# A change to a kernel

A Trainium2 kernel in raw Bass for eight cores. Each change is traced through the code before it is run; then its result is given, and at the end why.

## The inputs

From the reference program:

~~~python
D_MODEL = 1024
BATCH = 1
SEQ = 1024
DEPTH = 1
N_MEM = 256
MLSTM_HEADS = 4
MLSTM_HEAD_DIM = D_MODEL // 8
SB_HEADS = 4
SB_HEAD_DIM = D_MODEL // 16
MEM_HEADS = 4
MEM_HEAD_DIM = D_MODEL // 16
D_MLSTM = MLSTM_HEADS * MLSTM_HEAD_DIM
D_SB = SB_HEADS * SB_HEAD_DIM
D_MEMX = MEM_HEADS * MEM_HEAD_DIM
D_MIX = D_MLSTM + D_SB + D_MEMX
CONV_WIDTH = 4
CHUNK = 128
Q_BLOCK = 128
EPS = 1e-6
SPLIT_SIZES = (D_MLSTM,) * 5 + (MLSTM_HEADS, MLSTM_HEADS) + (D_SB,) * 4 + (D_MEMX,) * 2
D_IN = sum(SPLIT_SIZES)
kernel_name = "hybrid_mlstm_stickbreak_memxattn_layer"
_drawn_inputs = setup_inputs
def setup_inputs(seed: int = 0) -> dict:
    key = jax.random.key(seed)
    ks = jax.random.split(key, 16)
    f32 = jnp.float32
    nrm = lambda k, s: jax.random.normal(k, s, f32)
    return {
        "x": nrm(ks[0], (BATCH, SEQ, D_MODEL)),
        "mem": nrm(ks[1], (BATCH, N_MEM, D_MODEL)),
        "g_pre": 1.0 + 0.05 * nrm(ks[2], (D_MODEL,)),
        "w_in": nrm(ks[3], (D_MODEL, D_IN)) * D_MODEL ** -0.5,
        "conv_w": nrm(ks[4], (CONV_WIDTH, 2 * D_MLSTM)) * CONV_WIDTH ** -0.5,
        "conv_b": 0.01 * nrm(ks[5], (2 * D_MLSTM,)),
        "i_bias": 0.1 * nrm(ks[6], (MLSTM_HEADS,)),
        "f_bias": jnp.linspace(3.0, 6.0, MLSTM_HEADS, dtype=f32) + 0.1 * nrm(ks[7], (MLSTM_HEADS,)),
        "g_mlstm_head": 1.0 + 0.05 * nrm(ks[8], (D_MLSTM,)),
        "g_sb_head": 1.0 + 0.05 * nrm(ks[9], (D_SB,)),
        "g_mem_head": 1.0 + 0.05 * nrm(ks[10], (D_MEMX,)),
        "g_mem": 1.0 + 0.05 * nrm(ks[11], (D_MODEL,)),
        "w_mem_kv": nrm(ks[12], (D_MODEL, 2 * D_MEMX)) * D_MODEL ** -0.5,
        "w_out": nrm(ks[13], (D_MIX, D_MODEL)) * D_MIX ** -0.5,
        "g_post": 1.0 + 0.05 * nrm(ks[14], (D_MODEL,)),
    }
def setup_inputs(seed=0):
    import zlib
    import numpy as np
    out = dict(_drawn_inputs(seed))
    spreads = {}
    factors = {'conv_b': 21.575,
     'i_bias': 200.0,
     'g_mlstm_head': 15.199,
     'g_sb_head': 4.649,
     'g_mem_head': 4.639,
     'g_mem': 3.259}
    for name, (base, spread) in spreads.items():
        noise = np.random.default_rng([zlib.crc32(name.encode()), seed]).standard_normal(out[name].shape)
        drawn = base * np.exp(spread * noise) if base else spread * noise
        out[name] = __import__('jax').numpy.asarray(drawn.astype(out[name].dtype))
    for name, factor in factors.items():
        out[name] = (out[name] * factor).astype(out[name].dtype)
    return out
~~~

## The kernel

This version passes the check below. Parts that the changes do not touch are left out, as marked.

~~~python
from contextlib import ExitStack
import concourse.bass as bass
from concourse import mybir
ALU = mybir.AluOpType
ACT = mybir.ActivationFunctionType
AX_X = mybir.AxisListType.X
F32 = mybir.dt.float32
F32R = mybir.dt.float32r
BF16 = mybir.dt.bfloat16
NCORES = 8
P = 128
S = 1024
D = 1024
KT = D // P
NT = S // P
OWN = NT - 1
PRIOR = S - P
HALF = 512
NM = 256
H = 4
DH = 128
DA = 64
CW = 4
VW = DH + 1
# ... lines 25 to 31 left out
PW = 256
GW = 2 * H
VSW = PW + GW
HOME = {"k_s": "S0", "mem_k": "S1", "mem_v": "S2", "v_s": "T", "k_m0": "S1", "q_s": "S2", "q_c": "S0", "q_m0": "S2",
        "v_m0": "S0", "k_m1": "S1", "q_m1": "S2", "z_c": "K", "z_s": "T", "v_m1": "S0", "o_m0": "S2", "z_m0": "K",
        "o_m1": "T", "z_m1": "S1", "out2": "S2", "out3": "K", "out0": "H0", "out1": "H1"}
PANELS = list(HOME)
PANEL_COL = {"k_s": C_KS, "q_s": C_QS, "q_c": C_QC, "k_m0": C_KM, "k_m1": C_KM + PW, "q_m0": C_QM, "q_m1": C_QM + PW,
             "z_s": C_ZS, "z_c": C_ZC, "v_m0": C_VM, "v_m1": C_VM + PW, "o_m0": C_OM, "o_m1": C_OM + PW,
             "z_m0": C_ZM, "z_m1": C_ZM + PW}
IN_PANELS = list(PANEL_COL)
# ... lines 43 to 64 stand in the diff
LOW = 2 * KT
WEIGHTS_STAY = [(0, i, k) for k in range(KT) for i in range(2)] + [(1, 0, k) for k in range(KT)]
WEIGHTS_MOVE = [(i, 0, k) for k in range(KT) for i in range(2)] + [(0, 1, k) for k in range(KT)]
# ... lines 68 to 70 left out
def hybrid_block(nc, x, x_t, gate_in, mem, mem_t, params, w_in, w_vs, w_mem, w_out, g_post, out):
    with ExitStack() as ctx:
        def sem(name):
            return ctx.enter_context(nc.semaphore(name))
        at = {"next": -(-nc.sbuf_base // 64) * 64}
        size = {F32: 4, F32R: 4, BF16: 2}
        def region(nbytes):
            base = at["next"]
            at["next"] = base + -(-nbytes // 64) * 64
            assert at["next"] <= nc.sbuf_top, (at["next"], nc.sbuf_top)
# ... lines 81 to 113 left out
        def w_part(name, i):
            home = home_of(name)
            if home[0] == "H":
                n = int(home[1])
                return ht[:, i, :, PW * n:PW * n + PW]
            return (w_hi_of, w_lo_of)[i][home][:, :, :]
        def w_raw(name):
            home = home_of(name)
            if home[0] == "H":
                n = int(home[1])
                return x_raw[:, :, PW * n:PW * n + PW]
            return w_raw_of[home][:, :, :]
        mt = place(again(r_kst), "mt", [P, 2, KT, NM], F32R)
        m_raw = place(again(r_kst, KT * NM * 4), "m_raw", [P, KT, NM])
        k_stack = place(again(r_kst), "k_stack", [P, H, S], F32R)
# ... lines 129 to 133 left out
        k_s = place(again(r_k, 2 * S * 4), "k_s", [P, 2, S])
        ks_low = place(again(r_k, 2 * S * 4), "ks_low", [P, 2, S], F32R)
        q = again(r_k)
        yt_sc = [place(q, f"yt_sc_{part}", [P, H, P], F32R) for part in ("hi", "lo")]
# ... lines 138 to 141 left out
        v_s = place(again(r_v[1]), "v_s", [P, NT, H * DA])
# ... lines 143 to 146 left out
        rs_bc = place(again(r_bc), "rs_bc", [P, S])
# ... lines 148 to 154 left out
        k_c = place(r_c, "k_c", [P, 2, NM])
        v_c = place(r_c, "v_c", [P, 2, H * DA])
# ... lines 157 to 167 left out
        rm_bc = place(q, "rm_bc", [P, NM])
# ... lines 169 to 178 left out
        q_c = place(q, "q_c", [P, 2, P])
# ... lines 180 to 192 left out
        ident = place(r_c, "ident", [P, P])
# ... lines 194 to 203 left out
        rsx = place(r_c, "rsx", [P, NT + 2])
# ... lines 205 to 214 left out
        ps = ctx.enter_context(nc.psum_tensor("ps", [P, 8 * HALF], F32))
        def bank(b, n=HALF, off=0, parts=P):
            return ps[0:parts, b * HALF + off:b * HALF + off + n]
        s_par, s_gate, s_end, s_result, s_mt, s_mem = (sem(n) for n in (
            "s_par", "s_gate", "s_end", "s_result", "s_mt", "s_mem"))
        s_ks = [sem(f"s_ks{i}") for i in range(KT // 2)]
        s_xt = [sem(f"s_xt{i}") for i in range(KT)]
        s_x = [sem(f"s_x{i}") for i in range(3)]
        s_raw = {home: sem(f"s_raw_{home}") for home in ("S0", "S1", "S2", "T", "K", "H0", "H1", "H2")}
        ident_ready, consts_ready, warm_ready = sem("ident_ready"), sem("consts_ready"), sem("warm_ready")
        ks_hi, ks_lo, hi_done, lo_done, m_hi, m_lo = (sem(n) for n in (
            "ks_hi", "ks_lo", "hi_done", "lo_done", "m_hi", "m_lo"))
        sq_act, sq_dve, means_ready, factors_ready, bc_done, bc_ready = (sem(n) for n in (
            "sq_act", "sq_dve", "means_ready", "factors_ready", "bc_done", "bc_ready"))
        norms_ready = sem("norms_ready")
        kc_copied, ks_copied, kc_scaled, ks_scaled, ks_high, ks_lowed = (sem(n) for n in (
# ... lines 231 to 237 stand in the diff
            "fabs_ready", "fsoft", "lf_ready", "sums_done", "gm_ready", "gmt_done", "mrow_ready"))
        ct_done, cols_log, cols_ready, dm_masked, d_ready = (sem(n) for n in (
            "ct_done", "cols_log", "cols_ready", "dm_masked", "d_ready"))
        mem_scores_done, mx_ready, p_ready = sem("mem_scores_done"), sem("mx_ready"), sem("p_ready")
        p_turned, pct_ready, mem_sums_done = (sem(n) for n in ("p_turned", "pct_ready", "mem_sums_done"))
        z_done, k_ready, b_ready, a_ready, t_done, t_copied, av_done, os_ready = (sem(n) for n in (
            "z_done", "k_ready", "b_ready", "a_ready", "t_done", "t_copied", "av_done", "os_ready"))
        cv_scaled, cv_first, cv_sum, cv_sig, cv_out = (sem(n) for n in (
            "cv_scaled", "cv_first", "cv_sum", "cv_sig", "cv_out"))
        zsc_sig, y_sc = sem("zsc_sig"), sem("y_sc")
        ones_set = sem("ones_set")
        v_ready = [sem(f"v_ready{p}") for p in range(2)]
        kt_done, kw_ready, kv_done = sem("kt_done"), sem("kw_ready"), sem("kv_done")
        st_done, sd_ready, n_done, ns_first, cst_ready, inter_done, ns_done = (sem(n) for n in (
            "st_done", "sd_ready", "n_done", "ns_first", "cst_ready", "inter_done", "ns_done"))
        oz_sig, z_gated, g_done, y_m = (sem(n) for n in ("oz_sig", "z_gated", "g_done", "y_m"))
        yt_done, yt_high, yt_low = sem("yt_done"), sem("yt_high"), sem("yt_low")
        out_squared, res_ready = sem("out_squared"), sem("res_ready")
        self_act, self_dve, self_pool = sem("self_act"), sem("self_dve"), sem("self_pool")
        class Chain:
            def __init__(self, eng, s):
                self.eng, self.s, self.n = eng, s, 0
            def __call__(self, ins):
                ins.then_inc(self.s, 1)
# ... lines 262 to 271 left out
        def head_part(t, h):
            return t[DA * (h % 2):DA * (h % 2) + DA]
# ... lines 274 to 280 left out
        def _(sp):
# ... lines 282 to 284 left out
            def panel(name, after=()):
# ... lines 286 to 292 left out
                sp.dma_start(w_raw(name), src).then_inc(s_raw[HOME[name]], 16)
            for n in range(KT // 2):
                ks = slice(2 * n, 2 * n + 2)
                sp.dma_start(x_raw[:, ks, 0:HALF], x_t[0][:, ks, :]).then_inc(s_xt[n], 16)
            fetched.append("k_s")
            for n in range(KT // 2):
                ks = slice(2 * n, 2 * n + 2)
                sp.dma_start(x_raw[:, ks, HALF:S], x_t[1][:, ks, :]).then_inc(s_xt[KT // 2 + n], 16)
# ... lines 301 to 315 left out
            for h in range(H):
                sp.wait_ge(ks_lowed, h + 1)
                sp.dma_start(head_part(k_stack, h + 1)[:, h, :].bitcast(F32),
                             head_part(ks_low, h)[:, h // 2, :].bitcast(F32)).then_inc(ks_moved[h], 16)
# ... lines 320 to 348 left out
        def _(pool):
            chain = Chain(pool, self_pool)
            chain(pool.memset(ident[:, :], 0.0))
            pool.affine_select(out=ident[:, :], in_=ident[:, :], compare_op=ALU.not_equal, fill=1.0, base=0,
# ... lines 353 to 364 left out
            pool.affine_select(out=tri[:, 1, :], in_=tri[:, 1, :], compare_op=ALU.is_ge, fill=0.0, base=0,
                               pattern=[[1, P]], channel_multiplier=-1)
            pool.affine_select(out=maskb[:, :], in_=maskb[:, :], compare_op=ALU.is_gt, fill=NEG, base=0,
# ... lines 368 to 423 stand in the diff
                    pe.wait_ge(*release_of(before[-1]))
                return BANK[name]
            def product(dst, stat, move, passes, panel, first=0, end=3 * KT):
                for n in range(first, end):
                    i, j, k = passes[n]
                    if n == 0 and panel != "k_s":
                        wait_high(panel)
                    if n == LOW and panel != "k_s":
# ... lines 432 to 434 left out
            def features(name, panel, a, tok, first=0, end=3 * KT, src=htp):
                if first == 0:
                    open_group(name)
                last = product(bank(BANK[name], tok.stop - tok.start),
# ... lines 439 to 443 left out
            def tokens(name, panels, t, src=htp):
                open_group(name)
                for a, panel in enumerate(panels):
                    n = VSW if panel == "v_s" else PW
                    last = product(bank(BANK[name], n, PW * a), lambda i, k: src[i][:, k, P * t:P * t + P],
                                   lambda j, k: w_part(panel, j)[:, k, 0:n], WEIGHTS_MOVE, panel)
                last.then_inc(pj_done, 1)
# ... lines 451 to 461 left out
            for half in range(2):
                tok = slice(HALF * half, HALF * half + HALF)
                for n in range(KT // 2):
# ... lines 465 to 470 left out
                    if n:
                        if half == 0:
                            pe.wait_ge(ks_lo, n)
                        for a in range(2):
                            features(f"k_s{half}{a}", "k_s", a, tok, LOW + 2 * n - 2, LOW + 2 * n)
                if half == 0:
                    pe.wait_ge(ks_lo, KT // 2)
                for a in range(2):
                    features(f"k_s{half}{a}", "k_s", a, tok, LOW + KT - 2)
            pe.wait_ge(m_lo, KT)
            for n in range(2):
                features(f"mem_k{n}", "mem_k", n, slice(0, NM), src=mtp)
            for t in range(2):
                tokens(f"mem_v{t}", ("mem_v",), t, mtp)
            for t in range(NT):
                tokens(f"v_s{t}", ("v_s",), t)
# ... lines 487 to 494 stand in the diff
                pe.wait_ge(consts_ready, 1)
                pe.matmul(bank(7, OWN * H, H), tri[:, 0, :], lf[:, 0:OWN, :], start=True, stop=False,
                          skip_group_check=True)
                pe.matmul(bank(7, OWN * H), ones[:, :], lf_behind[:, :, :], start=False, stop=False,
                          skip_group_check=True)
                pe.matmul(bank(7, H, NT * H), tri[:, 1, :], lf[:, OWN, :], start=False, stop=True,
                          skip_group_check=True).then_inc(sums_done, 1)
            def key_part(a, half, part):
                features(f"k_m{a}{half}", f"k_m{a // 2}", a % 2, slice(HALF * half, HALF * half + HALF), KT * part,
                         KT * part + KT)
            def queries_turned():
                pe.wait_ge(qt_ready, 1)
                pe.wait_ge(bc_ready, 2)
                for m in range(2):
                    pe.transpose(bank(4, P, P * m), sq[:, P * m:P * m + P], ident[:, :])
                for h in range(H):
                    last = pe.transpose(bank(5, P, P * h), q_twice[:, h, :, :].rearrange("p a e -> p (a e)"),
                                        ident[:, :])
                last.then_inc(qt_done, 1)
            def maxima_turned():
                pe.wait_ge(gm_ready, 1)
                pe.transpose(bank(7, P, 0, H), gm[:, :], ident[:, :])
                pe.transpose(bank(7, P, P, H), la[:, OWN, :], ident[:, :]).then_inc(gmt_done, 1)
# ... lines 518 to 524 left out
            def sb_scores(h):
                if h == 0:
                    pe.wait_ge(p_ready, 1)
                else:
                    pe.wait_ge(k_ready, h)
                    pe.wait_ge(b_ready, h)
                pe.wait_ge(ks_high, h + 1)
                pe.wait_ge(ks_moved[h], 16)
                k = k_stack[:, h, :]
                for n in range(2):
                    keys = slice(HALF * n, HALF * n + HALF)
                    pe.matmul(bank(4 + n), q_hi[:, h, :], k[:, keys], start=True, stop=False)
                    pe.matmul(bank(4 + n), head_part(qs_lo, h)[:, h, :], head_part(k, h)[:, keys], start=False,
                              stop=(n == 0))
                pe.matmul(bank(5, P, HALF - P), identb[:, :], maskb[:, :], start=False, stop=True).then_inc(z_done, 1)
# ... lines 540 to 569 left out
            def mem_scores():
                pe.wait_ge(q_ready, 2)
                pe.wait_ge(q_low, 1)
                pe.wait_ge(kc_scaled, 1)
                for h in range(H):
                    last = pe.matmul(bank(4 + h % 2, NM, NM * (h // 2)), head_part(q_c, h)[:, h // 2, :],
                                     head_part(k_c, h)[:, h // 2, :], start=True, stop=True)
                last.then_inc(mem_scores_done, 1)
            def mem_turn(part):
                if part == 0:
                    pe.wait_ge(p_ready, 1)
                    pe.wait_ge(cols_log, 1)
                else:
                    pe.wait_ge(pct_ready, 1)
                for i in range(H):
                    c = P * (H * part + i)
                    last = pe.transpose(bank(6, P, P * i), pc[:, c:c + P], ident[:, :])
                last.then_inc(p_turned, 1)
# ... lines 588 to 651 left out
            def turn_sc():
                pe.wait_ge(y_sc, 1)
                for m in range(H):
                    last = pe.transpose(bank(6, P, P * m), gates[:, HALF + P * m:HALF + P * m + P], ident[:, :])
                last.then_inc(yt_done, 1)
            def turn_m(p):
# ... lines 658 to 662 left out
                    pe.wait_ge(sd_ready, 2)
                for n in range(2):
# ... lines 665 to 684 stand in the diff
            key_part(1, 0, 1)
            mem_values()
# ... lines 687 to 691 left out
            sb_scores(2)
# ... lines 693 to 698 left out
            sb_scores(3)
# ... lines 700 to 738 left out
            tokens("z_sc", ("z_s", "z_c"), OWN)
            inter(0)
            for half in range(2):
                for part in range(3):
# ... lines 743 to 750 stand in the diff
            values(1, 3)
            turn_keys(1, 1)
# ... lines 753 to 764 left out
            open_group("oz1")
# ... lines 766 to 771 left out
            tokens_of(1, "z_m1", 0, 3 * KT).then_inc(pj_done, 1)
            def y_part(k, i):
                return yt_sc[i][:, k - H, :] if k >= H else yt_m[k // 2][i][:, k % 2, :]
            def output_b(ks, first, last_of_all):
                for k in ks:
                    for n, (i, j) in enumerate(PASSES):
                        for a, panel in enumerate(("out2", "out3")):
                            ins = pe.matmul(bank(BANK["out_b"], PW, PW * a), y_part(k, i), w_part(panel, j)[:, k, :],
# ... lines 780 to 783 left out
            def output_a(ks, first, last_of_all):
                for k in ks:
                    for n, (i, j) in enumerate(PASSES):
                        ins = pe.matmul(bank(BANK["out_a"]), y_part(k, i), htp[j][:, k, 0:HALF],
# ... lines 788 to 794 left out
            wait_low("out1")
            output_a(early, True, False)
            open_group("out_b")
            wait_low("out3")
# ... lines 799 to 806 left out
        def _(act):
            chain = Chain(act, self_act)
            def func(dst, src, f, **kwargs):
                return act.activation(dst, src, f, **kwargs)
            act.dma_start(w_raw("k_s")[:, 0:2, :], w_in[IN_PANELS.index("k_s")][:, 0:2, :]).then_inc(s_ks[0], 16)
            act.dma_start(pt[:, :], params).then_inc(s_par, 16)
            for n in range(1, KT // 2):
                ks = slice(2 * n, 2 * n + 2)
                act.dma_start(w_raw("k_s")[:, ks, :], w_in[IN_PANELS.index("k_s")][:, ks, :]).then_inc(s_ks[n], 16)
# ... lines 816 to 822 stand in the diff
                func(w_part(name, 0), w_raw(name), ACT.Copy).then_inc(w_hi, 1)
            def x_high(half, n):
                tok = slice(HALF * half, HALF * half + HALF)
                act.wait_ge(s_xt[KT // 2 * half + n], 16)
                for k in (2 * n, 2 * n + 1):
                    func(ht[:, 0, k, tok], x_raw[:, k, tok], ACT.Copy, scale=pt[:, PT_GPRE + k:PT_GPRE + k + 1]
                         ).then_inc(hi_done, 1)
            def copy_group(name, dst, n, copied, count):
                act.wait_ge(pj_done, G[name] + 1)
                func(dst, bank(BANK[name], n), ACT.Copy).then_inc(copied, 1)
                act.wait_ge(copied, count)
                act.sem_inc(bank_free[BANK[name]], 1)
            def squares(src, t):
                chain(func(ps[:, 4 * HALF:6 * HALF], src, ACT.Square, accum_out=ssx[:, t:t + 1]))
                act.sem_inc(sq_act, 1)
            act.wait_ge(s_par, 16)
            for n in range(KT // 2):
                act.wait_ge(s_ks[n], 16)
                ks = slice(2 * n, 2 * n + 2)
                func(w_part("k_s", 0)[:, ks, :], w_raw("k_s")[:, ks, :], ACT.Copy).then_inc(ks_hi, 1)
# ... lines 843 to 863 left out
            squares(mraw[:, 0, :], NT)
            for n in range(2):
                copy_group(f"mem_v{n}", v_c[:, n, :], NM, kc_copied, n + 3)
# ... lines 867 to 870 left out
            chain(func(rsx[:, :], rsx[:, :], ACT.Ln))
            func(rsx[:, :], rsx[:, :], ACT.Exp, scale=-0.5).then_inc(factors_ready, 1)
            high("k_m0")
            high("q_s")
            high("q_c")
# ... lines 876 to 887 stand in the diff
            for i in range(2):
                func(q_twice[:, :, i, :], bank(b, PW).rearrange("p (h e) -> p h e", h=H), ACT.Copy, scale=own_rs)
            func(sq[:, 0:PW], bank(b, PW, PW), ACT.Copy, scale=own_rs).then_inc(qt_ready, 1)
# ... lines 891 to 893 left out
            func(q_hi[:, :, :].rearrange("p m t -> p (m t)"), bank(5), ACT.Copy).then_inc(q_ready, 1)
            func(q_c[:, :, :].rearrange("p m t -> p (m t)"), bank(4, PW), ACT.Copy).then_inc(q_ready, 1)
            high("q_m0")
            act.wait_ge(mx_ready, 1)
            for h in range(H):
                at_max = 2 * (h % 2) + h // 2
                c = func(pc[:, NM * h:NM * h + NM], bank(4 + h % 2, NM, NM * (h // 2)), ACT.Exp,
                         bias=nmx[:, at_max:at_max + 1], scale=DA ** -0.5, accum_out=sums[:, h:h + 1])
            c.then_inc(p_ready, 1)
            act.wait_ge(cols_log, 1)
            func(cols[:, 0:NT + 1, :], cols[:, 0:NT + 1, :], ACT.Exp).then_inc(cols_ready, 1)
# ... lines 905 to 909 left out
            def conv_first(kind, a):
                src, first, dst, c = conv_tile(kind, a)
                act.wait_ge(cv_scaled, conv_no(kind, a))
                func(dst, src[:, first:], ACT.Identity, bias=pt[:, PT_CB + c:PT_CB + c + 1],
                     scale=pt[:, PT_CW + 3 * KT + c:PT_CW + 3 * KT + c + 1]).then_inc(cv_first, 1)
            def conv_sigmoid(kind, a):
                src, first, dst, c = conv_tile(kind, a)
                act.wait_ge(cv_sum, conv_no(kind, a))
                func(src[:, first:], dst, ACT.Sigmoid).then_inc(cv_sig, 1)
            z = ps[:, 4 * HALF:6 * HALF]
            def sb_keep(h):
# ... lines 921 to 923 left out
                func(keep_of(h)[:, :], z, ACT.Sigmoid, scale=-(DA ** -0.5)).then_inc(k_ready, 1)
            def sb_beta(h):
                if h:
                    act.wait_ge(t_done, 2 * h)
                func(beta[:, :], z, ACT.Sigmoid, scale=DA ** -0.5).then_inc(b_ready, 1)
            def copy_values(p, n, t):
                name = f"v_m{p}_{t}"
                act.wait_ge(pj_done, G[name] + 1)
                func(v_m[p][:, t, :, 0:DH], bank(BANK[name], PW).rearrange("p (h e) -> p h e", h=2), ACT.Copy,
                     scale=rsx[:, t:t + 1]).then_inc(v_ready[p], 1)
                act.wait_ge(v_ready[p], n + 1)
                act.sem_inc(bank_free[BANK[name]], 1)
            def turned_shares(part):
                act.wait_ge(p_turned, part + 1)
                func(pc_t[:, HALF * part:HALF * part + HALF], bank(6), ACT.Copy).then_inc(pct_ready, 1)
# ... lines 939 to 973 left out
            conv_sigmoid("k", 1)
            high("q_m1")
            for n, t in enumerate(V_ORDER[4:6]):
                copy_values(0, n + 4, t)
            high("z_c")
            high("z_s")
            for n, t in enumerate(V_ORDER[6:]):
                copy_values(0, n + 6, t)
            high("v_m1")
            conv_first("q", 2)
            conv_first("q", 3)
            conv_sigmoid("q", 2)
            conv_sigmoid("q", 3)
            high("o_m0")
            conv_first("k", 2)
# ... lines 989 to 1021 stand in the diff
            act.wait_ge(pj_done, G["out_b"] + 1)
            func(bank(4), bank(BANK["out_b"]), ACT.Square, accum_out=sso[:, 0:1]).then_inc(out_squared, 1)
            act.wait_ge(pj_done, G["out_a"] + 1)
            func(bank(5), bank(BANK["out_a"]), ACT.Square, accum_out=sso[:, 1:2]).then_inc(out_squared, 1)
# ... lines 1026 to 1030 left out
        def _(dve):
            chain = Chain(dve, self_dve)
            def squares(src, t):
                chain(dve.scalar_tensor_tensor(out=ps[:, 6 * HALF:8 * HALF], in0=src, scalar=1.0, in1=src, op0=ALU.mult,
                                               op1=ALU.mult, accum_out=ssx[:, t:t + 1]))
                dve.sem_inc(sq_dve, 1)
            def x_low(half, n):
                tok = slice(HALF * half, HALF * half + HALF)
                for k in (2 * n, 2 * n + 1):
                    dve.wait_ge(hi_done, KT * half + k + 1)
                    dve.scalar_tensor_tensor(out=ht[:, 1, k, tok], in0=x_raw[:, k, tok],
                                             scalar=pt[:, PT_GPRE + k:PT_GPRE + k + 1],
                                             in1=ht[:, 0, k, tok].bitcast(F32), op0=ALU.mult, op1=ALU.subtract
# ... lines 1044 to 1054 stand in the diff
                dve.wait_ge(ks_hi, n + 1)
                ks = slice(2 * n, 2 * n + 2)
                dve.tensor_tensor(w_part("k_s", 1)[:, ks, :], w_raw("k_s")[:, ks, :],
                                  w_part("k_s", 0)[:, ks, :].bitcast(F32), ALU.subtract).then_inc(ks_lo, 1)
            for n in range(KT // 2):
                x_low(1, n)
            low("mem_k")
            for k in range(KT):
                dve.wait_ge(m_hi, k + 1)
                dve.scalar_tensor_tensor(out=mt[:, 1, k, :], in0=m_raw[:, k, :],
                                         scalar=pt[:, PT_GMEM + k:PT_GMEM + k + 1], in1=mt[:, 0, k, :].bitcast(F32),
                                         op0=ALU.mult, op1=ALU.subtract).then_inc(m_lo, 1)
            low("mem_v")
# ... lines 1068 to 1073 stand in the diff
            squares(xr_67[:, 1, :], 7)
            dve.wait_ge(s_mem, 16)
            squares(mraw[:, 1, :], NT + 1)
# ... lines 1077 to 1080 left out
            dve.tensor_scalar(rsx[:, :], ssx[:, :], 1.0 / D, EPS, ALU.mult, ALU.add).then_inc(means_ready, 1)
            dve.wait_ge(factors_ready, 1)
            def low_part_of_keys(h):
# ... lines 1084 to 1097 stand in the diff
            chain(dve.tensor_tensor(gt[:, :, :], gt[:, :, :], gbias.unsqueeze(1).broadcast_to([P, NT, 2 * H]), ALU.add))
# ... lines 1099 to 1104 stand in the diff
            dve.wait_ge(fsoft, 1)
            chain(dve.scalar_tensor_tensor(out=lf[:, :, :], in0=f_pre, scalar=0.0, in1=fabs[:, :, :], op0=ALU.min,
                                           op1=ALU.subtract))
            chain(dve.tensor_tensor(lf[:, :, :], lf[:, :, :], per_head(ok), ALU.mult))
            dve.wait_ge(consts_ready, 1)
            for h in range(H):
# ... lines 1111 to 1118 stand in the diff
            chain(dve.tensor_reduce(gm[:, :], prior.rearrange("p t h -> p h t"), AX_X, ALU.max))
# ... lines 1120 to 1127 stand in the diff
            dve.wait_ge(gmt_done, 1)
            chain(dve.tensor_reduce(mp[:, :], bank(7, P, 0, H), AX_X, ALU.max))
            chain(dve.tensor_tensor_scan(mrow[:, 0, :], ones[0:H, :], bank(7, P, P, H), NEG, ALU.mult, ALU.max))
            chain(dve.tensor_scalar(mrow[:, 0, :], mrow[:, 0, :], mp[:, :], None, ALU.max))
            dve.tensor_scalar(mdiag[:, :], ident[0:H, 0:H], mp[:, :], None, ALU.mult)
            dve.tensor_scalar(mrow[:, 1, :], mrow[:, 0, :], -1.0, None, ALU.mult).then_inc(mrow_ready, 1)
            dve.wait_ge(mem_scores_done, 1)
            chain(dve.tensor_reduce(mx[:, :], ps[:, 4 * HALF:6 * HALF].rearrange("p (h m) -> p h m", h=H), AX_X,
                                    ALU.max))
            dve.tensor_scalar(nmx[:, :], mx[:, :], -(DA ** -0.5), None, ALU.mult).then_inc(mx_ready, 1)
            dve.wait_ge(ct_done, 1)
            chain(dve.tensor_copy(mm[:, :, :].rearrange("p a h -> p (a h)"), bank(6, 2 * H)))
            dve.tensor_tensor(cols[:, 0:OWN, :], prior, mm[:, 0, :].unsqueeze(1).broadcast_to([P, OWN, H]),
                              ALU.subtract)
            dve.tensor_tensor(cols[:, OWN, :], mm[:, 0, :], mm[:, 1, :], ALU.subtract)
            dve.scalar_tensor_tensor(out=cols[:, NT, :], in0=bcol[:, :], scalar=-1.0, in1=mm[:, 1, :], op0=ALU.mult,
                                     op1=ALU.subtract)
            dve.tensor_copy(cols[:, NT + 1, :], la[:, OWN, :]).then_inc(cols_log, 1)
            dve.tensor_tensor(dm[:, :, :], bank(7).rearrange("p (h t) -> p h t", h=H),
                              maskd[:, :].unsqueeze(1).broadcast_to([P, H, P]), ALU.add).then_inc(dm_masked, 1)
            def conv_scale(kind, a):
                src = conv_tile(kind, a)[0]
                if kind == "q":
# ... lines 1151 to 1155 left out
                    dve.tensor_tensor(src, src, rs_bc[:, PRIOR - HALO:S], ALU.mult).then_inc(cv_scaled, 1)
                else:
                    b = BANK[f"k_m{a}0"]
                    dve.wait_ge(pj_done, G[f"k_m{a}1"] + 1)
                    dve.tensor_tensor(src, ps[:, b * HALF:b * HALF + S], rs_bc[:, :], ALU.mult).then_inc(cv_scaled, 1)
# ... lines 1161 to 1163 left out
            def conv_taps(kind, a):
# ... lines 1165 to 1167 left out
                for j in (2, 1, 0):
# ... lines 1169 to 1171 left out
                    ins = dve.scalar_tensor_tensor(out=o, in0=src[:, max(first - back, 0):width - back], scalar=w,
# ... lines 1173 to 1175 left out
                ins.then_inc(cv_sum, 1)
# ... lines 1177 to 1181 left out
            def sb_scan(h):
                keep = keep_of(h)
                dve.wait_ge(k_ready, h + 1)
                chain(dve.tensor_tensor_scan(keep[:, S - 1::-1], keep[:, S - 1::-1], keep[:, S - 1::-1], 1.0, ALU.mult,
                                             ALU.bypass))
            def sb_share(h):
                dve.wait_ge(b_ready, h + 1)
                dve.tensor_tensor(beta[:, 0:S - 1], beta[:, 0:S - 1], keep_of(h)[:, 1:S], ALU.mult
                                  ).then_inc(a_ready, 1)
            def sb_turned(h, part):
                dve.wait_ge(t_done, 2 * h + part + 1)
# ... lines 1193 to 1207 stand in the diff
            sb_turned(1, 1)
            sb_share(2)
            conv_scale("q", 1)
            conv_taps("k", 0)
            sb_turned(2, 0)
            sb_scan(3)
            sb_turned(2, 1)
            conv_scale("k", 1)
            sb_share(3)
            conv_taps("q", 0)
# ... lines 1218 to 1223 stand in the diff
            dve.tensor_copy(os_[:, :, :].rearrange("p h e -> p (h e)"), bank(7)).then_inc(os_ready, 1)
            dve.memset(v_m[0][:, :, :, DH:VW], 1.0).then_inc(ones_set, 1)
            conv_gate("q", 0)
# ... lines 1227 to 1234 left out
            chain(dve.tensor_scalar(ss8[:, :], ss8[:, :], 1.0 / DA, EPS, ALU.mult, ALU.add))
            dve.wait_ge(cv_out, conv_no("k", 1))
            def weighted_keys(p, r):
                n = len(ROUNDS) * p + r
                dve.wait_ge(kt_done, n + 1)
                if n >= 2:
                    dve.wait_ge(kv_done, n - 1)
                tiles = ROUNDS[r]
                w = cols[:, tiles[0]:tiles[-1] + 1, 2 * p:2 * p + 2]
                m = len(tiles)
                dve.tensor_tensor(kw[:, r % 2, 0:2 * m, :].rearrange("p (t h) e -> p t h e", h=2),
                                  bank(4, 2 * m * P).rearrange("p (t h e) -> p t h e", h=2, e=P),
                                  w.unsqueeze(3).broadcast_to([P, m, 2, P]), ALU.mult).then_inc(kw_ready, 1)
# ... lines 1248 to 1262 left out
            def pair_sums(p):
                hs = slice(2 * p, 2 * p + 2)
                dve.wait_ge(inter_done, p + 1)
                for n in range(2):
                    h = 2 * p + n
                    ins = dve.scalar_tensor_tensor(out=ns[:, h, :], in0=bank(7, VW, VW * n),
                                                   scalar=cols[:, OWN, h:h + 1], in1=ns[:, h, :], op0=ALU.mult,
                                                   op1=ALU.add)
                ins.then_inc(ns_done, 1)
# ... lines 1272 to 1296 left out
            def pair_out(p):
                for n in range(2):
                    h = 2 * p + n
                    ins = dve.scalar_tensor_tensor(out=gates[:, P * h:P * h + P], in0=ns[:, h, 0:DH],
                                                   scalar=cf4[:, h:h + 1], in1=sq[:, P * h:P * h + P], op0=ALU.mult,
                                                   op1=ALU.mult)
                ins.then_inc(y_m, 1)
            def turned_low(n, dst, width, first):
                dve.wait_ge(yt_high, n)
                for m in range(width // P):
                    ins = dve.scalar_tensor_tensor(out=dst[1][:, m, :], in0=bank(6, P, P * m),
# ... lines 1308 to 1313 stand in the diff
            conv_scale("q", 2)
            conv_scale("q", 3)
            weighted_keys(0, 2)
# ... lines 1317 to 1322 stand in the diff
            conv_gate("q", 3)
# ... lines 1324 to 1329 stand in the diff
                                           in1=gates[:, HALF:D], op0=ALU.mult, op1=ALU.mult))
            dve.sem_inc(bank_free[BANK["z_sc"]], 1)
            pair_sums(0)
            conv_gate("k", 2)
            dve.wait_ge(norms_ready, 1)
            chain(dve.tensor_tensor(cf8[:, :], ss8[:, :], r8[:, :], ALU.mult))
            chain(dve.tensor_tensor(os_[:, :, :], os_[:, :, :], cf8[:, :].unsqueeze(2).broadcast_to([P, 2 * H, DA]),
                                    ALU.mult))
# ... lines 1338 to 1357 stand in the diff
            gate_pair(1)
            pair_factors(1)
            pair_out(1)
            turned_low(3, yt_m[1], PW, 2)
# ... lines 1362 to 1364 left out
            for n, (name, first) in enumerate((("out_b", HALF), ("out_a", 0))):
                dve.wait_ge(out_squared, n + 1)
                chain(dve.tensor_tensor(result[:, first:first + HALF], bank(BANK[name]), gpost[:, first:first + HALF],
                                        ALU.mult))
            dve.wait_ge(norms_ready, 3)
            for half in range(2):
                cs = slice(HALF * half, HALF * half + HALF)
                dve.scalar_tensor_tensor(out=result[:, cs], in0=result[:, cs], scalar=rso[:, :], in1=x_own[:, cs],
                                         op0=ALU.mult, op1=ALU.add).then_inc(res_ready, 1)
def kernel(**inputs):
# ... lines 1375 to 1412 left out
    args = [nc.dram_tensor(n, maps[0][n].shape, f32, kind="ExternalInput").ap() for n in names]
    args.append(nc.dram_tensor("out", (P, D), f32, kind="ExternalOutput").ap())
# ... lines 1415 to 1417 left out
~~~

## The check

Each version is built for the chip and then run in the instruction-level simulator with its race detector on. The run must end, and the outputs must be finite and agree with the reference within bounds. A version can fail by a data race, a semaphore race, a deadlock, NaN or inf, wrong values, a read of memory that it has not written, or a refusal by the build. The simulator fills memory that was never written with NaN and refuses most reads of bytes that still belong to an earlier tile.

## Change 1, to the kernel above

~~~diff
--- before.py
+++ after.py
@@ -43,22 +43,17 @@
 LAST_USE = {"k_s": "k_s11", "mem_k": "mem_k1", "mem_v": "mem_v1", "v_s": "v_s7", "k_m0": "k_m11", "q_s": "q_sc", "q_c": "q_sc",
             "q_m0": "q_m1", "v_m0": "v_m0_6", "k_m1": "k_m31", "q_m1": "q_m3", "z_s": "z_sc", "z_c": "z_sc",
             "o_m0": "oz0", "z_m0": "oz0"}
-HI_ORDER = ["mem_k", "mem_v", "v_s", "k_m0", "q_s", "q_c", "q_m0", "v_m0", "k_m1", "q_m1", "z_c", "z_s", "v_m1",
-            "o_m0", "z_m0", "o_m1", "z_m1", "out2", "out3", "out0", "out1"]
-LOW_POOL = ["v_s", "k_m0", "q_c", "q_m0", "v_m0", "k_m1", "q_m1", "z_c", "z_s", "v_m1", "o_m0", "z_m0", "o_m1",
-            "z_m1", "out2", "out0", "out1"]
-LOW_DVE = ["mem_k", "mem_v", "q_s", "out3"]
-PIECE = 2
+SPLIT = ["mem_k", "mem_v", "v_s", "k_m0", "q_s", "q_c", "q_m0", "v_m0", "k_m1", "q_m1", "z_c", "z_s", "v_m1",
+         "o_m0", "z_m0", "o_m1", "z_m1", "out2", "out3", "out0", "out1"]
 BANK = {"k_s00": 0, "k_s01": 1, "k_s10": 2, "k_s11": 3, "mem_k0": 0, "mem_k1": 1, "mem_v0": 2, "mem_v1": 3}
 BANK |= {f"v_s{t}": t % 4 for t in range(NT)}
 BANK |= {"q_sc": 0, "k_m00": 2, "k_m01": 3, "k_m10": 0, "q_m0": 2, "q_m1": 3, "k_m11": 1}
 V_ORDER = [OWN] + list(range(OWN))
 BANK |= {f"v_m0_{t}": (n + 2) % 4 for n, t in enumerate(V_ORDER)}
 BANK |= {"q_m2": 0, "q_m3": 1, "k_m20": 2, "k_m21": 3, "z_sc": 0, "k_m30": 2, "k_m31": 3}
-BANK |= {f"v_m1_{t}": (1, 0)[n] for n, t in enumerate(V_ORDER[:2])}
-BANK |= {"oz0": 1}
-BANK |= {f"v_m1_{t}": (2, 3, 0)[n % 3] for n, t in enumerate(V_ORDER[2:])}
-BANK |= {"oz1": 1, "out_b": 3, "out_a": 2}
+BANK |= {f"v_m1_{OWN}": 1, "oz0": 0}
+BANK |= {f"v_m1_{t}": (1, 2, 3)[t % 3] for t in range(OWN)}
+BANK |= {"oz1": 0, "out_b": 3, "out_a": 2}
 GROUPS = list(BANK)
 G = {name: n for n, name in enumerate(GROUPS)}
 WARM_UP = 10
@@ -231,7 +226,7 @@
             "kc_copied", "ks_copied", "kc_scaled", "ks_scaled", "ks_high", "ks_lowed"))
         ks_moved = [sem(f"ks_moved{h}") for h in range(H)]
         qt_ready, qt_done, q_ready, q_low = sem("qt_ready"), sem("qt_done"), sem("q_ready"), sem("q_low")
-        w_hi, w_lo, w_lo_dve = sem("w_hi"), sem("w_lo"), sem("w_lo_dve")
+        w_hi, w_lo = sem("w_hi"), sem("w_lo")
         pj_done = sem("pj_done")
         bank_free = [sem(f"bank_free{b}") for b in range(4)]
         fabs_ready, fsoft, lf_ready, sums_done, gm_ready, gmt_done, mrow_ready = (sem(n) for n in (
@@ -368,56 +363,13 @@
                                pattern=[[-1, P]], channel_multiplier=1)
             pool.affine_select(out=maskd[:, :], in_=maskd[:, :], compare_op=ALU.is_ge, fill=NEG, base=0,
                                pattern=[[1, P]], channel_multiplier=-1).then_inc(consts_ready, 1)
-            lowered = []
-            def low(name):
-                assert name == LOW_POOL[len(lowered)], name
-                lowered.append(name)
-                pool.wait_ge(w_hi, HI_ORDER.index(name) + 1)
-                raw, hi, lo = w_raw(name), w_part(name, 0), w_part(name, 1)
-                for k in range(0, KT, PIECE):
-                    ks = slice(k, k + PIECE)
-                    ins = pool.tensor_tensor(lo[:, ks, :], raw[:, ks, :], hi[:, ks, :].bitcast(F32), ALU.subtract)
-                ins.then_inc(w_lo, 1)
-            low("v_s")
-            low("k_m0")
-            low("q_c")
-            pool.wait_ge(bc_ready, 1)
-            pool.wait_ge(ks_copied, 4)
-            for m in range(2):
-                for n in range(2):
-                    ks = slice(HALF * n, HALF * n + HALF)
-                    ins = pool.tensor_tensor(k_s[:, m, ks], k_s[:, m, ks], rs_bc[:, ks], ALU.mult)
-                ins.then_inc(ks_scaled, 1)
-            pool.wait_ge(bc_ready, 2)
-            pool.wait_ge(factors_ready, 1)
-            pool.wait_ge(kc_copied, 4)
-            pool.tensor_tensor(k_c[:, :, :], k_c[:, :, :], rm_bc[:, :].unsqueeze(1).broadcast_to([P, 2, NM]), ALU.mult)
-            pool.tensor_tensor(v_c[:, :, :], v_c[:, :, :], rsx[:, NT:NT + 2].unsqueeze(2).broadcast_to([P, 2, H * DA]),
-                               ALU.mult).then_inc(kc_scaled, 1)
-            low("q_m0")
-            low("v_m0")
-            low("k_m1")
-            low("q_m1")
-            low("z_c")
-            low("z_s")
-            low("v_m1")
-            low("o_m0")
-            low("z_m0")
-            low("o_m1")
-            low("z_m1")
-            low("out2")
-            low("out0")
-            low("out1")
         @block.tensor
         def _(pe):
             htp, mtp = (ht[:, 0], ht[:, 1]), (mt[:, 0], mt[:, 1])
             def wait_high(name):
-                pe.wait_ge(w_hi, HI_ORDER.index(name) + 1)
+                pe.wait_ge(w_hi, SPLIT.index(name) + 1)
             def wait_low(name):
-                if name in LOW_DVE:
-                    pe.wait_ge(w_lo_dve, LOW_DVE.index(name) + 1)
-                else:
-                    pe.wait_ge(w_lo, LOW_POOL.index(name) + 1)
+                pe.wait_ge(w_lo, SPLIT.index(name) + 1)
             def open_group(name):
                 before = [n for n in GROUPS[:G[name]] if BANK[n] == BANK[name]]
                 if before:
@@ -487,8 +439,8 @@
                 if t == 5:
                     pe.wait_ge(factors_ready, 1)
                     for m in range(NT + 2):
-                        last = pe.matmul(bank(4 + m // 4, P, P * (m % 4)), rsx[:, m:m + 1].broadcast_to([P, P]),
-                                         ident[:, :], start=True, stop=True)
+                        last = pe.transpose(bank(4 + m // 4, P, P * (m % 4)), rsx[:, m:m + 1].broadcast_to([P, P]),
+                                            ident[:, :])
                     last.then_inc(bc_done, 1)
             def gate_sums():
                 pe.wait_ge(lf_ready, 1)
@@ -665,20 +617,20 @@
                     c = P * (2 * p + n)
                     last = pe.transpose(bank(6, P, P * n), gates[:, c:c + P], ident[:, :])
                 last.then_inc(yt_done, 1)
+            tokens("q_sc", ("q_s", "q_c"), OWN)
             key_part(0, 0, 0)
-            tokens("q_sc", ("q_s", "q_c"), OWN)
             gate_sums()
+            queries_turned()
             key_part(0, 0, 1)
-            queries_turned()
             maxima_turned()
+            mem_scores()
             key_part(0, 0, 2)
-            mem_scores()
             maxima_spread()
             key_part(0, 1, 0)
+            sb_scores(0)
+            mem_turn(0)
             key_part(0, 1, 1)
             key_part(0, 1, 2)
-            sb_scores(0)
-            mem_turn(0)
             key_part(1, 0, 0)
             sb_scores(1)
             mem_turn(1)
@@ -743,8 +695,8 @@
                     key_part(3, half, part)
             values(1, OWN)
             turn_sc()
+            tokens("oz0", ("o_m0", "z_m0"), OWN)
             values(1, 0)
-            tokens("oz0", ("o_m0", "z_m0"), OWN)
             values(1, 1)
             values(1, 2)
             turn_keys(1, 0)
@@ -816,7 +768,7 @@
             act.preload_act_table_set("natural_log_exp_and_others")
             raised = []
             def high(name):
-                assert name == HI_ORDER[len(raised)], name
+                assert name == SPLIT[len(raised)], name
                 raised.append(name)
                 act.wait_ge(s_raw[HOME[name]], 16 * sum(HOME[n] == HOME[name] and n != "k_s"
                                                         for n in PANELS[:PANELS.index(name) + 1]))
@@ -876,12 +828,13 @@
             act.wait_ge(bc_done, 1)
             func(rs_bc[:, :], ps[:, 4 * HALF:6 * HALF], ACT.Copy).then_inc(bc_ready, 1)
             func(rm_bc[:, :], bank(6, NM), ACT.Copy).then_inc(bc_ready, 1)
+            for h in range(H):
+                act.wait_ge(ks_scaled, h // 2 + 1)
+                func(head_part(k_stack, h)[:, h, :], head_part(k_s, h)[:, h // 2, :], ACT.Copy).then_inc(ks_high, 1)
+            act.wait_ge(consts_ready, 1)
             act.wait_ge(fabs_ready, 1)
             chain(func(fabs[:, :, :], fabs[:, :, :], ACT.Exp, scale=-1.0))
             func(fabs[:, :, :], fabs[:, :, :], ACT.Ln, bias=onec[:, :]).then_inc(fsoft, 1)
-            for h in range(H):
-                act.wait_ge(ks_scaled, h // 2 + 1)
-                func(head_part(k_stack, h)[:, h, :], head_part(k_s, h)[:, h // 2, :], ACT.Copy).then_inc(ks_high, 1)
             own_rs = rsx[:, OWN:OWN + 1]
             act.wait_ge(pj_done, G["q_sc"] + 1)
             b = BANK["q_sc"]
@@ -989,33 +942,33 @@
             act.wait_ge(pj_done, G["z_sc"] + 1)
             func(gates[:, HALF:D], bank(BANK["z_sc"]), ACT.Sigmoid, scale=own_rs).then_inc(zsc_sig, 1)
             conv_sigmoid("k", 2)
+            high("z_m0")
             norm_factors(1, slice(0, 2 * H + 2))
             act.preload_act_table_set("sigmoid_and_others")
-            high("z_m0")
+            conv_first("k", 3)
             high("o_m1")
-            conv_first("k", 3)
             copy_values(1, 0, V_ORDER[0])
             turned_high(1, yt_sc, HALF, H)
-            copy_values(1, 1, V_ORDER[1])
-            conv_sigmoid("k", 3)
-            for n, t in enumerate(V_ORDER[2:4]):
-                copy_values(1, n + 2, t)
-            high("z_m1")
             def gate_sigmoid(p):
                 act.wait_ge(pj_done, G[f"oz{p}"] + 1)
                 if p:
                     act.wait_ge(z_gated, 1)
                 func(og[:, :], bank(BANK[f"oz{p}"]), ACT.Sigmoid, scale=own_rs).then_inc(oz_sig, 1)
+            conv_sigmoid("k", 3)
             gate_sigmoid(0)
+            high("z_m1")
+            copy_values(1, 1, V_ORDER[1])
+            high("out2")
+            copy_values(1, 2, V_ORDER[2])
+            copy_values(1, 3, V_ORDER[3])
+            high("out3")
             copy_values(1, 4, V_ORDER[4])
-            high("out2")
+            high("out0")
             copy_values(1, 5, V_ORDER[5])
-            high("out3")
             turned_high(2, yt_m[0], PW, 0)
+            high("out1")
             copy_values(1, 6, V_ORDER[6])
-            high("out0")
             copy_values(1, 7, V_ORDER[7])
-            high("out1")
             gate_sigmoid(1)
             norm_factors(2, slice(2 * H + 2, 3 * H))
             turned_high(3, yt_m[1], PW, 2)
@@ -1044,11 +997,11 @@
                                              ).then_inc(lo_done, 1)
             lowered = []
             def low(name):
-                assert name == LOW_DVE[len(lowered)], name
+                assert name == SPLIT[len(lowered)], name
                 lowered.append(name)
-                dve.wait_ge(w_hi, HI_ORDER.index(name) + 1)
+                dve.wait_ge(w_hi, SPLIT.index(name) + 1)
                 dve.tensor_tensor(w_part(name, 1), w_raw(name), w_part(name, 0).bitcast(F32), ALU.subtract
-                                  ).then_inc(w_lo_dve, 1)
+                                  ).then_inc(w_lo, 1)
             dve.wait_ge(s_par, 16)
             for n in range(KT // 2):
                 x_low(0, n)
@@ -1068,6 +1021,7 @@
             dve.wait_ge(ident_ready, 1)
             dve.tensor_copy(sel[:, :, :], ident[0:H, 0:H].unsqueeze(2).broadcast_to([H, H, P]))
             dve.wait_ge(warm_ready, 1)
+            low("v_s")
             dve.wait_ge(s_x[0], 16)
             squares(xr_45[:, 1, :], 5)
             dve.wait_ge(s_x[1], 16)
@@ -1084,14 +1038,26 @@
                 dve.wait_ge(ks_high, h + 1)
                 dve.tensor_tensor(head_part(ks_low, h)[:, h // 2, :], head_part(k_s, h)[:, h // 2, :],
                                   head_part(k_stack, h)[:, h, :].bitcast(F32), ALU.subtract).then_inc(ks_lowed, 1)
-            for t in range(NT):
+            def values_scaled(t):
                 dve.wait_ge(pj_done, G[f"v_s{t}"] + 1)
                 b = BANK[f"v_s{t}"]
                 dve.tensor_scalar(gt[:, t, :], bank(b, GW, PW), rsx[:, t:t + 1], None, ALU.mult)
                 chain(dve.tensor_scalar(v_s[:, t, :], bank(b, PW), rsx[:, t:t + 1], None, ALU.mult))
                 dve.sem_inc(bank_free[b], 1)
-                if t == 4:
-                    low("q_s")
+            for t in range(4):
+                values_scaled(t)
+            low("k_m0")
+            values_scaled(4)
+            low("q_s")
+            values_scaled(5)
+            low("q_c")
+            dve.wait_ge(bc_ready, 1)
+            dve.wait_ge(ks_copied, 4)
+            for m in range(2):
+                dve.tensor_tensor(k_s[:, m, :], k_s[:, m, :], rs_bc[:, :], ALU.mult).then_inc(ks_scaled, 1)
+            values_scaled(6)
+            low_part_of_keys(0)
+            values_scaled(7)
             def per_head(t):
                 return t.unsqueeze(2).broadcast_to([P, NT, H])
             dve.wait_ge(s_gate, 16)
@@ -1099,6 +1065,7 @@
             i_pre, f_pre = gt[:, :, 0:H], gt[:, :, H:2 * H]
             dve.scalar_tensor_tensor(out=fabs[:, :, :], in0=f_pre, scalar=-1.0, in1=f_pre, op0=ALU.mult, op1=ALU.max
                                      ).then_inc(fabs_ready, 1)
+            low_part_of_keys(1)
             chain(dve.tensor_scalar(okneg[:, :], ok, -1.0, -NEG, ALU.add, ALU.mult))
             chain(dve.tensor_tensor(la[:, :, :], i_pre, per_head(ok), ALU.mult))
             chain(dve.tensor_tensor(la[:, :, :], la[:, :, :], per_head(okneg[:, :]), ALU.add))
@@ -1111,8 +1078,13 @@
                 ins = dve.tensor_tensor_scan(lf_behind[:, ::-1, h], ones[:, 0:OWN], lf[:, OWN - 1::-1, h], 0.0,
                                              ALU.mult, ALU.add)
             ins.then_inc(lf_ready, 1)
-            low_part_of_keys(0)
-            low_part_of_keys(1)
+            low_part_of_keys(2)
+            low_part_of_keys(3)
+            dve.wait_ge(bc_ready, 2)
+            dve.wait_ge(kc_copied, 4)
+            dve.tensor_tensor(k_c[:, :, :], k_c[:, :, :], rm_bc[:, :].unsqueeze(1).broadcast_to([P, 2, NM]), ALU.mult)
+            dve.tensor_tensor(v_c[:, :, :], v_c[:, :, :], rsx[:, NT:NT + 2].unsqueeze(2).broadcast_to([P, 2, H * DA]),
+                              ALU.mult).then_inc(kc_scaled, 1)
             dve.wait_ge(sums_done, 1)
             prior = la[:, 0:OWN, :]
             chain(dve.tensor_tensor(prior, prior, bank(7, OWN * H, H).rearrange("p (t h) -> p t h", h=H), ALU.add))
@@ -1120,8 +1092,6 @@
             dve.tensor_tensor(gm[:, :], gm[:, :], bank(7, H), ALU.max)
             dve.tensor_copy(bcol[:, :], bank(7, H, NT * H))
             dve.tensor_tensor(la[:, OWN, :], la[:, OWN, :], bank(7, H, NT * H), ALU.subtract).then_inc(gm_ready, 1)
-            low_part_of_keys(2)
-            low_part_of_keys(3)
             dve.wait_ge(q_ready, 1)
             dve.tensor_tensor(qs_lo[:, :, :].rearrange("p m t -> p (m t)"), bank(5),
                               q_hi[:, :, :].rearrange("p m t -> p (m t)").bitcast(F32), ALU.subtract).then_inc(q_low, 1)
@@ -1193,15 +1163,17 @@
                 if part == 0:
                     dve.wait_ge(a_ready, h + 1)
                 dve.tensor_copy(share_of(h)[:, HALF * part:HALF * part + HALF], bank(6)).then_inc(t_copied, 1)
+            low("q_m0")
+            sb_scan(0)
+            sb_share(0)
             for h in range(H):
                 dve.wait_ge(ks_moved[h], 16)
             conv_scale("k", 0)
-            sb_scan(0)
-            sb_share(0)
             sb_scan(1)
             sb_turned(0, 0)
             sb_turned(0, 1)
             sb_share(1)
+            low("v_m0")
             sb_turned(1, 0)
             sb_scan(2)
             conv_scale("q", 0)
@@ -1218,6 +1190,7 @@
             conv_taps("q", 1)
             conv_gate("k", 0)
             sb_turned(3, 0)
+            low("k_m1")
             sb_turned(3, 1)
             conv_taps("k", 1)
             dve.wait_ge(av_done, H)
@@ -1308,6 +1281,9 @@
                                                    scalar=pt[:, PT_GHEAD + first + m:PT_GHEAD + first + m + 1],
                                                    in1=dst[0][:, m, :].bitcast(F32), op0=ALU.mult, op1=ALU.subtract)
                 ins.then_inc(yt_low, 1)
+            low("q_m1")
+            low("z_c")
+            low("z_s")
             dve.wait_ge(cols_ready, 1)
             weighted_keys(0, 0)
             weighted_keys(0, 1)
@@ -1317,6 +1293,7 @@
             decayed_scores(0)
             weighted_keys(0, 3)
             conv_taps("q", 2)
+            low("v_m1")
             first_values(0)
             conv_taps("q", 3)
             conv_gate("q", 2)
@@ -1324,6 +1301,7 @@
             state_copy(0)
             conv_scale("k", 2)
             conv_taps("k", 2)
+            low("o_m0")
             own_rs = rsx[:, OWN:OWN + 1]
             dve.wait_ge(zsc_sig, 1)
             chain(dve.scalar_tensor_tensor(out=gates[:, HALF:D], in0=bank(BANK["z_sc"]), scalar=own_rs,
@@ -1338,20 +1316,26 @@
             dve.tensor_tensor(gates[:, HALF:D], gates[:, HALF:D], os_[:, :, :].rearrange("p h e -> p (h e)"), ALU.mult
                               ).then_inc(y_sc, 1)
             conv_scale("k", 3)
+            low("z_m0")
             conv_taps("k", 3)
             dve.memset(v_m[1][:, :, :, DH:VW], 1.0).then_inc(ones_set, 1)
+            turned_low(1, yt_sc, HALF, H)
             conv_gate("k", 3)
-            turned_low(1, yt_sc, HALF, H)
-            weighted_keys(1, 0)
+            low("o_m1")
             gate_pair(0)
             pair_factors(0)
             pair_out(0)
+            low("z_m1")
+            weighted_keys(1, 0)
+            low("out2")
             weighted_keys(1, 1)
+            low("out3")
             weighted_keys(1, 2)
             turned_low(2, yt_m[0], PW, 0)
             weighted_keys(1, 3)
+            low("out0")
             decayed_scores(1)
-            low("out3")
+            low("out1")
             first_values(1)
             state_copy(1)
             pair_sums(1)
~~~

### Trace

1. Hunks in order.
   - Tables: `HI_ORDER`, `LOW_POOL`, `LOW_DVE` and `PIECE` become one list `SPLIT`. `BANK` moves `oz0`/`oz1` to bank 0 and the `v_m1` tiles to banks 1, 2, 3.
   - `w_lo_dve` is dropped. The Pool block loses every `low`, the scaling of `k_s`, `k_c` and `v_c`, and its waits.
   - PE: `wait_low` uses `w_lo`; the ten broadcasts become `pe.transpose` into banks 4 to 6; `q_sc`, `queries_turned`, `mem_scores`, `sb_scores(0)`, `mem_turn(0)` and `oz0` move earlier.
   - ACT: `ks_high` copies precede the `fabs` work, a `consts_ready` wait is added, and later `high` and `copy_values` calls are reordered.
   - DVE: all 21 `low` calls, the scaling, `values_scaled`, key low parts moved earlier, `sb_scan(0)`/`sb_share(0)` ahead of the `ks_moved` waits, and a new order of pair 1 work.

2. Does the `low` sequence match `SPLIT`? DVE reads mem_k, mem_v, v_s, k_m0, q_s, q_c, q_m0, v_m0, k_m1, q_m1, z_c, z_s, v_m1, o_m0, z_m0, o_m1, z_m1, out2, out3, out0, out1: 21 names in list order, so the assertion holds. Each adds exactly one to `w_lo`; `wait_low("out3")` is 19 and `wait_low("out1")` is 21. One engine increments, so a value of n names the first n panels.
   The printed `high` calls end z_m0, o_m1, z_m1, out2, out3, out0, out1, also in order.

3. Do group numbers still match PE issue order? `q_sc` closes first, then `k_m00` after part 2. At the end PE issues `values(1, OWN)`, `oz0`, `values(1, 0)`, and so on; `BANK` inserts v_m1_7, oz0, v_m1_0..6, oz1, out_b, out_a. They agree.

4. Bank predecessors. v_m1_7 in bank 1 follows q_m3. oz0 in bank 0 follows z_sc, released by `dve.sem_inc(bank_free[BANK["z_sc"]], 1)`. v_m1_0 in bank 1 follows v_m1_7; v_m1_1 in bank 2 follows k_m30; v_m1_2 in bank 3 follows k_m31; v_m1_3 in bank 1 follows v_m1_0; v_m1_6 follows v_m1_3. oz1 follows oz0, out_b follows v_m1_5, out_a follows v_m1_4. `open_group` takes `before[-1]`; the body of `release_of` is left out, so only its generic use is visible.

5. Transposes: is the value the same? With `in_[k, i] = rsx[k]`, in.T @ identity gives out[i, j] = rsx[j], as the matmul did. Output is fp32 in PSUM, 128 columns at offsets inside one bank; m = 0, 4 and 9 land in banks 4, 5 and 6. Nothing accumulates there, so the cleared bits of the bank lose no partial sum.

6. Start of DVE. `low("v_s")` now stands before `means_ready`. It waits for `w_hi` 3. ACT's `high("v_s")` is in left-out lines; if it stood behind ACT's wait for the means, the two would block. The printed lines do not show that.

7. The `v_s` loop. DVE runs `values_scaled(0..3)`, `low("k_m0")`, 4, `low("q_s")`, 5, `low("q_c")`, then waits `bc_ready` 1. PE reaches t = 5 with bank 1 freed by tile 1, and `bc_done` needs only `factors_ready`. ACT does `high` of k_m0, q_s and q_c before its `bc_done` wait; the previous panels' last uses are mem_k1, mem_v1 and k_s11, all earlier than v_s0. No cycle. PE's tiles 6 and 7 need banks 2 and 3, freed by tiles 2 and 3.

8. Key scaling. DVE waits `ks_copied` 4 and raises `ks_scaled` to 1 and 2. ACT head 0 waits 1, head 2 waits 2. `ks_low` shares the bytes of `k_s`: is a low part written before the high copy reads? `low_part_of_keys(h)` waits `ks_high` h+1, and that ACT copy follows `ks_scaled`, which orders the in-place write as well. Heads 0, 1, 2 and 3 each appear once. SP sends each after `ks_lowed` h+1.

9. ACT now finishes four key copies before `fabs_ready`. DVE's `low_part_of_keys(0)` and then `fabs_ready` need only earlier copies; `fsoft` follows `fabs_ready`. Then `lf_ready` feeds `gate_sums`, whose PE predecessors q_sc and k_m00 part 0 have low parts from step 7, with banks 0 and 2 freed by tiles 4 and 6. The added `consts_ready` wait is met by Pool, which now depends on nobody here.

10. Memory side. DVE waits `bc_ready` 2 and `kc_copied` 4, having waited `factors_ready` already, then scales k_c and v_c; `kc_scaled` rides on the second. The Trainium skill's PSUM page says the VectorE queue is strict FIFO, and the first product precedes it there. All operands are in SBUF and start at partition 0. `mem_scores` also waits `q_low`, so DVE's read of bank 5 is over before PE overwrites it. DVE issues `gm_ready` and `q_low` before waiting `gmt_done`; PE issues `maxima_turned` before `mem_scores`. This order closes.

11. `sb_scores(0)` before `key_part(0, 1, 1)`: it waits `p_ready` and `ks_moved[0]`. `p_ready` comes from `mx_ready`, from `mem_scores_done`. DVE reaches `mx_ready` without k_m01. Banks 4 and 5 were last read by the Exp calls that end with `p_ready`. `mem_turn(0)` writes bank 6 after `cols_log`, which follows DVE's copy of bank 6.

12. `sb_scan(0)` now precedes the `ks_moved` waits. Might it overwrite bytes the DMAs read? Scan and share work in place on `keep` and `beta`, which ACT wrote without those waits in either order; the first new DVE writer, `conv_scale("k", 0)`, still follows all four. It needs k_m01, whose remaining parts wait on DVE only for `low("k_m0")`, which is earlier.

13. `low("v_m0")` after `sb_share(1)` and `low("k_m1")` after `sb_turned(3, 0)`: raw panels follow q_sc and k_m11. `conv_scale("k", 1)` has already required k_m11, so the second can be fetched. The places of the matching `high` calls are left out; a cycle with ACT cannot be excluded there. `low("q_m1")`, z_c and z_s follow ACT's `conv_sigmoid("k", 1)` and copies 4 and 5, whose DVE inputs (`conv_taps("k", 1)`, `low("v_m0")`) are earlier.

14. z_m0: last K use is z_sc, and ACT already waited z_sc. `low("z_m0")` sits before `conv_taps("k", 3)`, while ACT's `high("z_m0")` needs only `conv_sigmoid("k", 2)`, supplied earlier. `oz0` then runs. DVE `turned_low(1)` precedes `conv_gate("k", 3)`; ACT has `turned_high(1)` before `conv_sigmoid("k", 3)`, the same direction.

15. Pair 1. `low("out2")` needs oz0 and copy of v_m1_0; `low("out3")` needs the copy of v_m1_2, which PE issues before `turn_keys(1, 0)`. `turned_low(2)` needs copy 5 and `turn_m(0)`, fed by `pair_out(0)` earlier. `low("out0")` and `low("out1")` need ACT work already behind `turned_high(2)`, or right after it.

16. Danger: `high("out0")` writes `ht[:, 0, :, 0:256]`, holding tokens 0 and 1, earlier than before. It follows `copy_values(1, 4, V_ORDER[4])`; V_ORDER[4] is tile 3, so that call waits for v_m1_3. PE matmuls complete in order, so all reads of tiles 0 to 3 are over. v_m1_4..6 read columns from 512 up, and oz1 reads tile 7. `out1` takes 256:512, also covered. DVE's low halves follow `w_hi`.

17. Weighing: no printed line gives a fault. The riskiest new access is the out0 write into `ht`, closed by the tile 3 wait in `copy_values(1, 4, V_ORDER[4])`. Remaining doubt is a cross-queue deadlock through the unseen places of `high("v_s")`, `high("v_m0")` and `high("k_m1")`. The forecast is a pass.

Verdict before the run: it passes the check (chance of passing: 82 in 100).

### Result

The version passed the check.

## Why change 1 passed

A near version failed with a data race:

~~~text
RaceCondition: Single-core race (core 0)
READ(onec_136) without proper synchronization with prior op WRITE(onec_136) which is Pool instruction #11, but this READ is only synchronized with Pool instructions through #7.
Prior Instruction I-238 :  PL Memset out=[dt.float32@onec_136_set:[[1, 128], [1, 1]]] mode=Const constant=1065353216 
Current Instruction I-2192 : ACT Activation wait:S[self_act]>=7 out=[dt.float32@fabs_120_set:[[32, 128], [1, 32]]] in=[dt.float32@fabs_120_set:[[32, 128], [1, 32]], dt.float32@onec_136_set:[[1, 128], [1, 1]], 1, 0] func=ActivationFunctionType.Ln  update:S[fsoft]++1
Prior Instruction Traceback:
  File 
~~~

From that version to this one:

~~~diff
--- before.py
+++ after.py
@@ -832,4 +832,5 @@
                 act.wait_ge(ks_scaled, h // 2 + 1)
                 func(head_part(k_stack, h)[:, h, :], head_part(k_s, h)[:, h // 2, :], ACT.Copy).then_inc(ks_high, 1)
+            act.wait_ge(consts_ready, 1)
             act.wait_ge(fabs_ready, 1)
             chain(func(fabs[:, :, :], fabs[:, :, :], ACT.Exp, scale=-1.0))
~~~

The weak point is ACT's second `fabs` operation, `func(fabs[:, :, :], fabs[:, :, :], ACT.Ln, bias=onec[:, :])`. It reads `onec`, which a Pool memset writes. The line that keeps the read right is the added `act.wait_ge(consts_ready, 1)`. `consts_ready` is raised by Pool's last printed `affine_select`. The memset's own line is not printed; the pass shows that this increment covers it.

In the kernel before the change no such wait was printed in front of the `fabs` work. A likely protection there is indirect: Pool's `low("v_s")` stood behind the setup and raised `w_lo`. PE waited for that through `wait_low`, then raised `pj_done`. DVE waited for that before `fabs_ready`, and ACT waited for `fabs_ready`. The change removes the Pool `low` calls and makes DVE raise `w_lo`, so that path no longer carries Pool's progress.

The near version differs only by lacking the wait. Its message names the pair: Pool instruction #11, the `Memset` of `onec_136`, against the `Ln` activation, synchronized with Pool only through #7. The ordering rule comes from the message and code: a read on another engine needs a semaphore path from the write, however early the memset was issued. The loss of the path through `w_lo` is inferred from the printed code. No chip run is shown.

The trace in hindsight. The outcome was forecast right, but the risk that the near version exposes was not traced. Step 9 decided the matter only in passing: it says "The added `consts_ready` wait is met by Pool" and checks for deadlock, without naming `onec` or the lost `w_lo` path. Step 17 then ranked the out0 write into `ht` as riskiest; its order argument stands on recount.

One wording in step 16 is false: columns 0:256 of `ht` hold tokens 0 to 255, which are tiles 0 and 1, not "tokens 0 and 1". The step's order argument speaks of tiles and is not affected.

Steps 4, 6 and 13 rested partly on left-out lines: the body of `release_of` and the places of `high("v_s")`, `high("v_m0")` and `high("k_m1")`. The pass settles for the simulator that none of these gives a deadlock.

To carry over. When work moves off an engine that also initialised constants, check each reader of those constants on the other engines for a remaining semaphore path from the write, since the removed work's increments may have been that path.
